# A change to a kernel

A Trainium2 kernel in raw Bass. Each change is traced through the code before it is run; then its result is given, and at the end why.

## The inputs

From the reference program:

~~~python
D_MODEL = 1024
BATCH = 1
SEQ = 1024
DEPTH = 1
EPS = 1e-6
MEM_LEN = 256
RET_HEADS = 4
RET_DK = 128
RET_DV = 128
RET_QK_WIDTH = RET_HEADS * RET_DK
RET_V_WIDTH = RET_HEADS * RET_DV
RET_CHUNK = 128
ROPE_BASE = 10000.0
S5_GROUPS = 16
S5_GROUP_DIM = 16
S5_STATE = 64
S5_WIDTH = S5_GROUPS * S5_GROUP_DIM
S5_DT_MIN = 0.001
S5_DT_MAX = 0.1
MEM_HEADS = 4
MEM_HEAD_DIM = 64
MEM_WIDTH = MEM_HEADS * MEM_HEAD_DIM
N_BRANCHES = 3
IN_SPLITS = (RET_QK_WIDTH, RET_QK_WIDTH, RET_V_WIDTH, RET_V_WIDTH, S5_WIDTH, MEM_WIDTH, N_BRANCHES * D_MODEL)
IN_COLS = sum(IN_SPLITS)
PEER_HEADS = 8
PEER_NKEYS = 128
PEER_EXPERTS = PEER_NKEYS * PEER_NKEYS
PEER_QDIM = 256
PEER_HALF = PEER_QDIM // 2
PEER_TOPK = 16
PEER_BLOCK = 128
kernel_name = "hybrid_retention_s5_memattn_peer_block"
~~~

The reference program's inputs, by name, type and shape:

~~~text
x: float32 [1, 1024, 1024]
mem: float32 [1, 256, 1024]
positions: int32 [1, 1024]
norm_mix: float32 [1, 1024]
w_in: float32 [1, 1024, 5632]
norm_mem: float32 [1, 1024]
w_mem_kv: float32 [1, 1024, 512]
s5_a_re: float32 [1, 16, 64]
s5_a_im: float32 [1, 16, 64]
s5_log_dt: float32 [1, 16]
s5_b_re: float32 [1, 16, 64, 16]
s5_b_im: float32 [1, 16, 64, 16]
s5_c_re: float32 [1, 16, 16, 64]
s5_c_im: float32 [1, 16, 16, 64]
s5_d: float32 [1, 256]
s5_w_glu: float32 [1, 256, 512]
w_branch_ret: float32 [1, 512, 1024]
w_branch_s5: float32 [1, 256, 1024]
w_branch_mem: float32 [1, 256, 1024]
w_out: float32 [1, 1024, 1024]
norm_ffn: float32 [1, 1024]
peer_w_q: float32 [1, 1024, 2048]
peer_keys: float32 [1, 8, 2, 128, 128]
peer_u: float32 [1, 16384, 1024]
peer_v: float32 [1, 16384, 1024]
norm_final: float32 [1024]
~~~

## The kernel

This version passes the check below. Parts that the changes do not touch are left out, as marked.

~~~python
import math
from contextlib import ExitStack
import numpy as np
import concourse.bass as bass
from concourse import mybir
F32 = mybir.dt.float32
BF16 = mybir.dt.bfloat16
I32 = mybir.dt.int32
U32 = mybir.dt.uint32
ALU = mybir.AluOpType
ACT = mybir.ActivationFunctionType
AX = mybir.AxisListType
P = 128
SEQ, D = 1024, 1024
TB = SEQ // P
KD = D // P
# ... lines 17 to 27 left out
def constants():
# ... lines 29 to 31 left out
    for h, g in enumerate(GAMMA):
# ... lines 33 to 37 left out
            np.tile(np.arange(P, dtype=np.float64), (P, 1)),
            np.tile(np.arange(50, dtype=np.float64), (P, 1))]
    return np.ascontiguousarray(np.concatenate(rows, 1).astype(np.float32))
C_ID, C_DEC, C_KF, C_QF, C_INV, C_IOTA, C_IOTA50 = 0, 128, 640, 644, 648, 712, 840
C_COLS = 890
def mixer_steps():
    main = [("z", ct, hf) for hf in range(2) for ct in range(4)]
    for hp in range(2):
        for tb in range(TB):
            main += [("qk", hp, tb), ("vg", hp, tb)]
    for dh in range(2):
        for br in range(3):
            main += [("gate", dh, br, tb) for tb in range(TB)]
    first = 8
    extra = {}
    def put(slot, job):
        extra.setdefault(slot, []).append(job)
    for hp in range(2):
        for tb in range(TB):
            at = 2 * (first + hp * 16 + 2 * tb)
            put(at + 4, ("turn", hp, tb))
            put(at + 6, ("score", hp, tb))
            put(at + 7, ("mix", hp, tb))
            put(at + 8, ("flip", hp, tb))
    chain = [(tb, mp) for tb in range(TB) for mp in range(2)]
    for c, (tb, mp) in enumerate(chain):
        for k, name in enumerate(("ascore", "aturn", "amix", "aflip")):
            put(2 * first + 6 + 4 * c + k, (name, tb, mp))
    for s in range(S5T):
        for hf in range(2):
            put(2 * first + 6 * s + 3 * hf, ("bu", s, hf))
            put(2 * first + 6 * s + 3 * hf + 6, ("y", s, hf))
    glu = 2 * first + 6 * S5T + 8
    put(glu, ("glu", 0))
    put(glu + 2, ("glu", 1))
    last = {}
    steps = []
    def splits(n):
# ... lines 76 to 94 stand in the diff
            steps += extra.pop(at, [])
            if at == glu + 3:
                steps += branch_rows((4, 5, 6, 7))
        if m in SPLIT_AT:
            steps += splits(SPLIT_AT[m])
        if unit == ("gate", 0, 1, 0):
            steps += branch_rows((0, 1, 2, 3))
        if unit[0] == "gate" and unit[2] == 2 and unit[3] >= 2:
            steps.append(("gturn", unit[1], unit[3] - 2))
            if unit[3] == TB - 1:
                if unit[1] == 1:
                    steps += [("gturn", 1, TB - 2), ("gturn", 1, TB - 1)]
        if unit[0] == "gate" and unit[1] == 1 and unit[2] == 0 and unit[3] < 2:
            steps.append(("gturn", 0, TB - 2 + unit[3]))
    assert not extra, extra
    steps += [("out", dh, tb) for dh in range(2) for tb in range(TB)]
    return steps
LOADS = [("z", None, ("z", 3, 1)), ("qk", 0, ("qk", 0, TB - 1)), ("vg", 0, ("vg", 0, TB - 1)),
         ("mem", None, ("mv", 1)), ("qk", 1, ("qk", 1, TB - 1)), ("vg", 1, ("vg", 1, TB - 1))]
LOADS += [("gate", (dh, br), ("gate", dh, br, TB - 1)) for dh in range(2) for br in range(3)]
LOADS += [("out", dh, ("out", dh, TB - 1)) for dh in range(2)]
LOAD_NO = {(k, a): n for n, (k, a, _) in enumerate(LOADS)}
BUFFER = [2, 0, 1, 2, 2, 0, 1, 2, 0, 1, 2, 0, 1, 2]
SPLIT_AT = {13: 4, 23: 5, 24: 6, 39: 7, 40: 8, 48: 9, 56: 10, 64: 11, 72: 12, 80: 13}
MAIN = ("z", "qk", "vg", "gate")
OWN_BANK = ("bu", "y", "split", "param")
def build_mixer(nc, ins, h_sb, mem_map):
    steps = mixer_steps()
    main_no = {s: n for n, s in enumerate([s for s in steps if s[0] in MAIN])}
    misc_no = {s: n for n, s in enumerate([s for s in steps if s[0] not in MAIN + OWN_BANK])}
    gate_no = {s: n for n, s in enumerate([s for s in steps if s[0] == "gate"])}
    bu_no = {s: n for n, s in enumerate([s for s in steps if s[0] == "bu"])}
    chain_no = {(tb, mp): 2 * tb + mp for tb in range(TB) for mp in range(2)}
    turn_no = {(hp, tb): hp * TB + tb for hp in range(2) for tb in range(TB)}
    ctx = ExitStack()
    ctx.enter_context(nc.allow_non_contiguous_dma("small parameter columns"))
    at = {k: v for k, v in mem_map.items()}
    def sb(region, name, shape, dt=F32):
        size = int(np.prod(shape[1:])) * (2 if dt == BF16 else 4)
# ... lines 134 to 136 left out
        return nc.alloc_sbuf_tensor_at(name, shape, dt, offset=off)
    def sem(name):
        return ctx.enter_context(nc.semaphore(name))
# ... lines 140 to 142 left out
    small = sb("const", "small", [P, 22, 8])
    levels = sb("const", "levels", [P, 2, 9, S5T])
    gains = sb("const", "gains", [P, 2, KD])
# ... lines 146 to 165 left out
    zhl = sb("zt", "zhl", [P, 4, TB, 2, P], BF16)
    again("zt")
    merT_hi = sb("zt", "merT_hi", [P, 4, TB, 2, P], BF16)
    memT = sb("ret", "memT", [P, KD, MEM])
    mem_x = sb("ret", "mem_x", [P, 2, D])
    again("ret")
    retT = sb("ret", "retT", [P, RH, TB, 2, P], BF16)
    bbT = sb("s5c", "bbT", [P, 2, S5T, P])
    cT = sb("s5c", "cT", [P, 2, S5T, P])
    wglu = sb("s5c", "wglu", [P, 2, 512])
    again("s5c")
    merged = sb("s5c", "merged", [P, TB, HALF])
    btab = sb("tmp", "btab", [P, 2, S5T, 16])
    rope = sb("tmp", "rope", [P, 2, TB, 64])
    bsrc = sb("tmp", "bsrc", [P, 2, S5T, P])
    btmp = sb("tmp", "btmp", [P, 2, S5T, P])
    again("tmp", 5120)
    qk = sb("tmp", "qk", [P, 2, HALF])
    vg = sb("tmp", "vg", [P, 2, HALF])
    qkr = sb("tmp", "qkr", [P, HALF])
    kdec = sb("tmp", "kdec", [P, 2, 256])
    sT = sb("tmp", "sT", [P, 256])
    ret = sb("tmp", "ret", [P, 256])
    state = sb("tmp", "state", [P, RH, P])
    pT = sb("tmp", "pT", [P, HALF])
    mo = sb("tmp", "mo", [P, P])
    junk = sb("tmp", "junk", [P, P])
    again("tmp")
    merT_lo = sb("tmp", "merT_lo", [P, 4, TB, 2, P], BF16)
    gp = sb("tmp", "gp", [P, 2, HALF])
    xr = sb("tmp", "xr", [P, 2, HALF])
    sg = sb("sg", "sg", [P, 2, HALF])
    rt = sb("sg", "rt", [P, 2, 256])
    main_ps = [ctx.enter_context(nc.psum_tensor(f"main{i}", [P, HALF], F32)) for i in range(2)]
    misc_ps = [ctx.enter_context(nc.psum_tensor(f"misc{i}", [P, HALF], F32)) for i in range(2)]
    bu_ps = [ctx.enter_context(nc.psum_tensor(f"bu{i}", [P, HALF], F32)) for i in range(2)]
    p_ps = bu_ps
    y_ps = [ctx.enter_context(nc.psum_tensor(f"y{i}", [P, HALF], F32)) for i in range(2)]
# ... lines 204 to 209 stand in the diff
    wfull_in = sem("wfull_in")
    staged = [sem(f"staged{i}") for i in range(2)]
    split_hi, split_done = sem("split_hi"), sem("split_done")
    nh_done, nl_done = sem("nh_done"), sem("nl_done")
    xr_in = [sem(f"xr_in{i}") for i in range(2)]
    sq_done = sem("sq_done")
    rs_done = sem("rs_done")
    n_ready = sem("n_ready")
    main_full, main_out = sem("main_full"), sem("main_out")
    misc_full, misc_out = sem("misc_full"), sem("misc_out")
    p_full, p_out = sem("p_full"), sem("p_out")
    bu_full, bu_out = sem("bu_full"), sem("bu_out")
    y_full = sem("y_full")
    xst_ready = sem("xst_ready")
    half_ready = sem("half_ready")
    bb_ready = sem("bb_ready")
    cneg_ready = sem("cneg_ready")
    ydu_ready = sem("ydu_ready")
    gelu_ready = sem("gelu_ready")
    exp_ready = sem("exp_ready")
    gsig_ready = sem("gsig_ready")
    lam_ready = sem("lam_ready")
    ang_ready = sem("ang_ready")
    rope_ready = sem("rope_ready")
    rot_done = sem("rot_done")
    kdec_done = sem("kdec_done")
    vgate_done = sem("vgate_done")
    ret_done = sem("ret_done")
    retraw_done = sem("retraw_done")
    sg_ready = sem("sg_ready")
    glu_tanh = sem("glu_tanh")
    merged_done = sem("merged_done")
    dchain, pchain, achain = sem("dve_step"), sem("pool_step"), sem("act_step")
    split_no = {s: n for n, s in enumerate([s for s in steps if s[0] == "split"])}
    def weights(eng, kind, arg):
        n = LOAD_NO[(kind, arg)]
        eng.wait_ge(split_done, split_no[("split", n, 3)] + 1)
        return wring[BUFFER[n]]
    def branch_weights(eng, row):
        eng.wait_ge(split_done, split_no[("split", "br", row)] + 1)
    STAGED, per = {}, [0, 0]
    for s in [s for s in steps if s[0] == "split"]:
        per[split_no[s] % 2] += 2 if s[1] != "br" and LOADS[s[1]][0] in ("qk", "vg") else 1
        STAGED[s] = 16 * per[split_no[s] % 2]
    def split_target(s):
        _, n, i = s
        if n == "br":
            return wbr[:, i, 0, :], wbr[:, i, 1, :]
        w = wring[BUFFER[n]][:, 2 * i:2 * i + 2, :, :]
        return w[:, :, 0, :], w[:, :, 1, :]
    def split_source(s):
        t = stage[:, split_no[s] % 2, :]
        return t if s[1] == "br" else t.rearrange("p (k n) -> p k n", k=2)
    def target_free(eng, s):
        _, n, i = s
        if n == "br":
            for last in (("glu", 1),) if i >= 4 else (("aflip", TB - 1, 1), ("flip", 1, TB - 1)):
                eng.wait_ge(misc_out, misc_no[last] + 1)
            return
        before = [m for m in range(n) if BUFFER[m] == BUFFER[n]]
        if before:
            done_by_pe(eng, LOADS[before[-1]][2])
        if n in (1, 2):
            done_by_pe(eng, ("xturn", TB - 1, 1))
    def done_by_pe(eng, step):
        if step[0] in MAIN:
            eng.wait_ge(main_full, main_no[step] + 1)
# ... lines 277 to 282 stand in the diff
        sp.dma_start(con[:, :], ins["consts"]).then_inc(con_in, 16)
        w_in = ins["w_in"].rearrange("(k p) n -> p k n", p=P)
        w_out = ins["w_out"].rearrange("(k p) n -> p k n", p=P)
        for tb in range(TB):
# ... lines 287 to 292 stand in the diff
            k = split_no[s]
            if k >= 2:
                sp.wait_ge(split_done, k - 1)
            dst, ready = stage[:, k % 2, :], staged[k % 2]
            _, n, i = s
            if n == "br":
                name, first = branch_name[0 if i < 4 else 4 if i < 6 else 6]
                sp.dma_start(dst, ins[name][(i - first) * P:(i - first + 1) * P, :]).then_inc(ready, 16)
                continue
            kind, arg, _ = LOADS[n]
            dst = dst.rearrange("p (k n) -> p k n", k=2)
            if kind in ("qk", "vg"):
                for j, base in enumerate((Q0, K0) if kind == "qk" else (V0, G0)):
                    sp.dma_start(dst[:, :, 256 * j:256 * j + 256],
                                 w_in[:, 2 * i:2 * i + 2, base + 256 * arg:base + 256 * arg + 256]).then_inc(ready, 8 * 2)
            elif kind == "gate":
                col = GATE0 + (1, 2, 0)[arg[1]] * D + arg[0] * HALF
                sp.dma_start(dst, w_in[:, 2 * i:2 * i + 2, col:col + HALF]).then_inc(ready, 16)
            else:
                sp.dma_start(dst, w_out[:, 2 * i:2 * i + 2, arg * HALF:(arg + 1) * HALF]).then_inc(ready, 16)
            if s == ("split", 2, 3):
                done_by_pe(sp, ("z", 3, 1))
                sp.dma_start(wfull[:, :, :], ins["w_mem_kv"].rearrange("(k p) n -> p k n", p=P)).then_inc(wfull_in, 16)
        for n in range(2 * TB):
            dh, tb = divmod(n, TB)
            if n >= 2:
# ... lines 319 to 340 stand in the diff
            i.then_inc(pchain, 1)
            chain += 1
            pool.wait_ge(pchain, chain)
        link(pool.memset(stat[:, 32:48], -0.5))
        def root(n):
            pool.wait_ge(sq_done, n + 1)
            link(pool.tensor_scalar(stat[:, n:n + 1], stat[:, n:n + 1], 1.0 / D, EPS, ALU.mult, ALU.add))
            pool.tensor_tensor(stat[:, 16 + n:17 + n], stat[:, n:n + 1], stat[:, 32:33], ALU.pow).then_inc(rs_done, 1)
        for n in range(TB):
            root(n)
        for n, (_, tb, kh) in enumerate([s for s in steps if s[0] == "xturn"]):
            pool.wait_ge(nh_done, n + 1)
            pool.tensor_tensor(nhl[:, 4 * kh:4 * kh + 4, tb, 1, :], nT[:, 4 * kh:4 * kh + 4, tb * P:(tb + 1) * P],
                               nhl[:, 4 * kh:4 * kh + 4, tb, 0, :], ALU.subtract).then_inc(nl_done, 1)
        root(TB)
        root(TB + 1)
        pool.wait_ge(rope_ready, 2)
        def rotate(hp, tb):
            n = turn_no[(hp, tb)]
            pool.wait_ge(main_out, main_no[("qk", hp, tb)] + 1)
            if n >= 1:
                done_by_pe(pool, ("turn", *divmod(n - 1, TB)))
                pool.wait_ge(kdec_done, n)
            src = qk[:, n % 2, :].rearrange("p (h c d) -> p h c d", h=4, c=2)
            dst = qkr[:, :].rearrange("p (h c d) -> p h c d", h=4, c=2)
            cos = rope[:, 0, tb, :].unsqueeze(1).to_broadcast([P, 4, 64])
            sin = rope[:, 1, tb, :].unsqueeze(1).to_broadcast([P, 4, 64])
            t = [rt[:, i, :].rearrange("p (h d) -> p h d", h=4) for i in range(2)]
            pool.tensor_tensor(dst[:, :, 0, :], src[:, :, 0, :], cos, ALU.mult)
            pool.tensor_tensor(dst[:, :, 1, :], src[:, :, 0, :], sin, ALU.mult)
            pool.tensor_tensor(t[0], src[:, :, 1, :], sin, ALU.mult)
            link(pool.tensor_tensor(t[1], src[:, :, 1, :], cos, ALU.mult))
            pool.tensor_tensor(dst[:, :, 0, :], dst[:, :, 0, :], t[0], ALU.subtract)
            pool.tensor_tensor(dst[:, :, 1, :], dst[:, :, 1, :], t[1], ALU.add).then_inc(rot_done, 1)
        def gate_value(hp, tb):
            n = turn_no[(hp, tb)]
            pool.wait_ge(gsig_ready, n + 1)
            pool.wait_ge(main_out, main_no[("vg", hp, tb)] + 1)
            th = sg[:, n % 2, 0:256]
            link(pool.tensor_scalar(th, th, 1.0, 0.5, ALU.add, ALU.mult))
            g = vg[:, n % 2, 256:512]
            pool.tensor_tensor(g, g, th, ALU.mult).then_inc(vgate_done, 1)
        def normed(hp, tb):
            n = turn_no[(hp, tb)]
            pool.wait_ge(retraw_done, 2 * n + 2)
            s2, s3 = stat[:, 48:50], stat[:, 50:52]
            link(pool.tensor_scalar(s2, s2, 1.0 / RD, EPS, ALU.mult, ALU.add))
            link(pool.tensor_tensor(s3, s2, stat[:, 32:34], ALU.pow))
            g = vg[:, n % 2, 256:512]
            link(pool.tensor_tensor(g.rearrange("p (h d) -> p h d", h=2), g.rearrange("p (h d) -> p h d", h=2),
                                    s3.unsqueeze(2).to_broadcast([P, 2, P]), ALU.mult))
            pool.tensor_tensor(ret[:, :], ret[:, :], g, ALU.mult).then_inc(ret_done, 1)
        for s in steps:
            if s[0] == "qk":
                rotate(s[1], s[2])
            if s[0] == "vg":
                gate_value(s[1], s[2])
            if s[0] == "mix":
                normed(s[1], s[2])
            if s[0] == "gate" and s[2] > 0:
                _, dh, br, tb = s
                n = gate_no[s]
                pool.wait_ge(p_out, n + 1)
                pool.tensor_tensor(merged[:, tb, :], merged[:, tb, :], gp[:, n % 2, :], ALU.add).then_inc(merged_done, 1)
    @block.scalar
    def _(act):
        chain = 0
        def link(i):
            nonlocal chain
            i.then_inc(achain, 1)
            chain += 1
            act.wait_ge(achain, chain)
        def squares(n, src):
            act.activation(prod_x[:, n % 2, :], src, ACT.Square, accum_out=stat[:, n:n + 1]).then_inc(sq_done, 1)
        prod_x = stage
        for tb in range(TB):
            act.wait_ge(x_in[tb], 16)
            if tb >= 2:
# ... lines 419 to 430 stand in the diff
            act.wait_ge(ang_ready, 2)
            act.activation(sm(S_SIN), sm(S_T1), ACT.Sin).then_inc(lam_ready, 1)
            act.activation(sm(S_COS), sm(S_T2), ACT.Sin).then_inc(lam_ready, 1)
            act.wait_ge(rope_ready, 1)
# ... lines 435 to 441 stand in the diff
                act.wait_ge(staged[k % 2], STAGED[s])
                act.activation(split_target(s)[0], split_source(s), ACT.Copy).then_inc(split_hi, 1)
            if s[0] == "xturn":
                _, tb, kh = s
                act.wait_ge(misc_out, misc_no[s] + 1)
                act.activation(nhl[:, 4 * kh:4 * kh + 4, tb, 0, :], nT[:, 4 * kh:4 * kh + 4, tb * P:(tb + 1) * P],
                               ACT.Copy).then_inc(nh_done, 1)
            if s[0] in MAIN:
                m = main_no[s]
                act.wait_ge(main_full, m + 1)
                src = main_ps[m % 2][:, :]
            if s[0] == "z":
                _, ct, hf = s
                act.activation(zT[:, ct, hf * HALF:(hf + 1) * HALF], src, ACT.Copy).then_inc(main_out, 1)
            elif s[0] == "qk":
                n = turn_no[(s[1], s[2])]
                if n >= 2:
                    act.wait_ge(rot_done, n - 1)
                if n == 0:
                    done_by_pe(act, ("bturn", S5T - 2))
                act.activation(qk[:, n % 2, :], src, ACT.Copy).then_inc(main_out, 1)
            elif s[0] == "vg":
                n = turn_no[(s[1], s[2])]
                if n >= 2:
                    done_by_pe(act, ("mix", *divmod(n - 2, TB)))
                    act.wait_ge(ret_done, n - 1)
                    act.wait_ge(vgate_done, n - 1)
                act.activation(sg[:, n % 2, 0:256], src[:, 256:512], ACT.Tanh, scale=0.5).then_inc(gsig_ready, 1)
                act.activation(vg[:, n % 2, :], src, ACT.Copy).then_inc(main_out, 1)
            elif s[0] == "gate":
                n = gate_no[s]
                if n >= 2:
                    act.wait_ge(p_out, n - 1)
                else:
                    act.wait_ge(vgate_done, 2 * TB)
                act.activation(sg[:, n % 2, :], src, ACT.Tanh, scale=0.5).then_inc(main_out, 1)
            elif s[0] == "turn":
                _, hp, tb = s
# ... lines 480 to 508 left out
            elif s[0] == "glu":
                hf = s[1]
                done_by_pe(act, s)
                for o, ps in enumerate((misc_ps[misc_no[s] % 2], bu_ps[1])):
                    act.activation(zT[:, o, hf * HALF:(hf + 1) * HALF], ps[:, :], ACT.Tanh, scale=0.5).then_inc(glu_tanh, 1)
    @block.tensor
    def _(pe):
# ... lines 516 to 531 left out
        for s in steps:
            k = s[0]
            if k == "xturn":
                _, tb, kh = s
                ps = free(s)
                pe.wait_ge(n_ready, tb + 1)
                for i in range(4):
                    mm = pe.transpose(ps[:, i * P:(i + 1) * P], xs[:, tb, (4 * kh + i) * P:(4 * kh + i + 1) * P], ident)
                mm.then_inc(misc_full, 1)
            elif k == "mturn":
                _, mt, kh = s
                ps = free(s)
                pe.wait_ge(n_ready, TB + mt + 1)
                for i in range(4):
                    mm = pe.transpose(ps[:, i * P:(i + 1) * P], mem_x[:, mt, (4 * kh + i) * P:(4 * kh + i + 1) * P], ident)
                mm.then_inc(misc_full, 1)
            elif k == "bturn":
                ps = free(s)
                pe.wait_ge(bb_ready, 1)
                for i in range(4):
                    mm = pe.transpose(ps[:, i * P:(i + 1) * P], bsrc[:, i // 2, s[1] + i % 2, :], ident)
                mm.then_inc(misc_full, 1)
            elif k == "z":
# ... lines 555 to 558 left out
                pe.wait_ge(misc_out, misc_no[("xturn", 4 * hf + 3, 1)] + 1)
# ... lines 560 to 669 left out
            elif k == "y":
# ... lines 671 to 675 left out
                for c in range(2):
                    mm = pe.matmul(y_ps[hf][:, :], cT[:, c, st, :], ysc[:, hf, c, :],
                                   start=st % 4 == 0 and c == 0, stop=st % 4 == 3 and c == 1)
                mm.then_inc(y_full, 1)
            elif k == "glu":
# ... lines 681 to 685 left out
                for bank, col in ((ps, 2), (bu_ps[1], 3), (bu_ps[0], 0), (y_ps[hf], 1)):
                    for c in range(2):
                        mm = pe.matmul(bank[:, :], wglu[:, c, col * P:(col + 1) * P],
# ... lines 689 to 711 left out
            elif k == "gturn":
                _, dh, tb = s
                ps = free(s)
                pe.wait_ge(merged_done, dh * 2 * TB + TB + tb + 1)
                for i in range(4):
                    mm = pe.transpose(ps[:, i * P:(i + 1) * P], merged[:, tb, i * P:(i + 1) * P], ident)
                mm.then_inc(misc_full, 1)
            elif k == "out":
                _, dh, tb = s
                w = weights(pe, "out", dh)
                ps = free(s)
                pe.wait_ge(misc_out, misc_no[("gturn", 1, TB - 1)] + 1)
                for kd in range(KD):
                    src = merT_lo if kd < 4 else merT_hi
                    mm = three(ps[:, :], lambda i: src[:, kd % 4, tb, i, :], lambda i: w[:, kd, i, :],
                               kd == 0, kd == KD - 1)
                mm.then_inc(misc_full, 1)
    @block.vector
    def _(dve):
        chain = 0
        def link(i):
            nonlocal chain
            i.then_inc(dchain, 1)
            chain += 1
            dve.wait_ge(dchain, chain)
        sm = lambda k: small[:, k, :]
        tt, ts, stt = dve.tensor_tensor, dve.tensor_scalar, dve.scalar_tensor_tensor
        def reduced(dst_sin, dst_cos, ang, tmp):
            link(ts(tmp, ang, 1.0 / (2.0 * math.pi), MAGIC, ALU.mult, ALU.add))
            link(ts(tmp, tmp, -MAGIC, None, ALU.add))
            link(stt(dst_sin, tmp, -TWO_PI_HI, ang, ALU.mult, ALU.add))
            link(stt(dst_sin, tmp, -TWO_PI_MID, dst_sin, ALU.mult, ALU.add))
            link(stt(dst_sin, tmp, -TWO_PI_LO, dst_sin, ALU.mult, ALU.add))
            link(ts(dst_sin, dst_sin, PI_BELOW, -PI_BELOW, ALU.min, ALU.max))
            link(stt(dst_cos, dst_sin, -1.0, dst_sin, ALU.mult, ALU.max))
            return ts(dst_cos, dst_cos, -1.0, math.pi / 2, ALU.mult, ALU.add)
        def norm(tb):
# ... lines 749 to 760 stand in the diff
            link(tt(ang, pos, inv, ALU.mult))
            reduced(rope[:, 1, :, :], rope[:, 0, :, :], ang, tmp).then_inc(rope_ready, 1)
            dve.wait_ge(rope_ready, 1)
            dve.wait_ge(lam_ready, 4)
            link(tt(sm(S_LRE), sm(S_MAG), sm(S_COS), ALU.mult))
            link(tt(sm(S_LIM), sm(S_MAG), sm(S_SIN), ALU.mult))
            link(ts(sm(S_LRE), sm(S_LRE), -1.0, None, ALU.add))
            link(tt(sm(S_T0), sm(S_ARE), sm(S_ARE), ALU.mult))
            link(tt(sm(S_T3), sm(S_AIM), sm(S_AIM), ALU.mult))
            link(tt(sm(S_DEN), sm(S_T0), sm(S_T3), ALU.add))
            link(dve.reciprocal(sm(S_DEN), sm(S_DEN)))
            link(tt(sm(S_T0), sm(S_LRE), sm(S_ARE), ALU.mult))
            link(tt(sm(S_T3), sm(S_LIM), sm(S_AIM), ALU.mult))
            link(tt(sm(S_T0), sm(S_T0), sm(S_T3), ALU.add))
            link(tt(sm(S_CR), sm(S_T0), sm(S_DEN), ALU.mult))
            link(tt(sm(S_T0), sm(S_LIM), sm(S_ARE), ALU.mult))
# ... lines 777 to 782 stand in the diff
            re, im, t0, t1 = bsrc[:, 0, :, :], bsrc[:, 1, :, :], btmp[:, 0, :, :], btmp[:, 1, :, :]
            tt(t0, im, ci, ALU.mult)
            link(tt(t1, re, ci, ALU.mult))
            tt(re, re, cr, ALU.mult)
            link(tt(im, im, cr, ALU.mult))
            tt(re, re, t0, ALU.subtract)
            tt(im, im, t1, ALU.add).then_inc(bb_ready, 1)
            dve.wait_ge(c_in, 48)
            ts(cT[:, 1, :, :], cT[:, 1, :, :], -1.0, None, ALU.mult).then_inc(cneg_ready, 1)
            dve.tensor_copy(levels[:, 0, 0, :], sm(S_COS))
            link(dve.tensor_copy(levels[:, 1, 0, :], sm(S_SIN)))
            for k in range(8):
                cn, sn, c2, s2 = levels[:, 0, k, :], levels[:, 1, k, :], levels[:, 0, k + 1, :], levels[:, 1, k + 1, :]
                tt(sm(S_T0), sn, sn, ALU.mult)
                tt(sm(S_T1), cn, sn, ALU.mult)
                link(tt(c2, cn, cn, ALU.mult))
                tt(c2, c2, sm(S_T0), ALU.subtract)
                link(ts(s2, sm(S_T1), 2.0, None, ALU.mult))
            dve.memset(btab[:, 0, :, 0:1], 1.0)
            link(dve.memset(btab[:, 1, :, 0:1], 0.0))
            for k in range(4):
                n = 1 << k
                cn = levels[:, 0, k, :].unsqueeze(2).to_broadcast([P, S5T, n])
                sn = levels[:, 1, k, :].unsqueeze(2).to_broadcast([P, S5T, n])
                c, s_, t0, t1 = btab[:, 0, :, 0:n], btab[:, 1, :, 0:n], btmp[:, 0, :, 0:n], btmp[:, 1, :, 0:n]
                tt(t0, s_, sn, ALU.mult)
                tt(t1, c, sn, ALU.mult)
                tt(btab[:, 0, :, n:2 * n], c, cn, ALU.mult)
                link(tt(btab[:, 1, :, n:2 * n], s_, cn, ALU.mult))
                tt(btab[:, 0, :, n:2 * n], btab[:, 0, :, n:2 * n], t0, ALU.subtract)
                link(tt(btab[:, 1, :, n:2 * n], btab[:, 1, :, n:2 * n], t1, ALU.add))
            for m in range(2):
                dve.wait_ge(rs_done, TB + m + 1)
                ts(mem_x[:, m, :], mem_x[:, m, :], stat[:, 24 + m:25 + m], None, ALU.mult).then_inc(n_ready, 1)
        def tables(st):
            if st:
                dve.wait_ge(xst_ready, 2 * st)
            else:
                done_by_pe(dve, ("z", 3, 1))
                dve.wait_ge(nl_done, 2 * TB)
            c, s_ = tab[:, 0, :], tab[:, 1, :]
            link(dve.tensor_copy(tab[:, :, 0:16], btab[:, :, st, :]))
            for k in range(4, 9):
                n = 1 << k
                cn, sn = levels[:, 0, k, st:st + 1], levels[:, 1, k, st:st + 1]
                tmp_c, tmp_s = prod[:, 0, 0:n], prod[:, 1, 0:n]
                ts(tmp_c, s_[:, 0:n], sn, None, ALU.mult)
                link(ts(tmp_s, c[:, 0:n], sn, None, ALU.mult))
                stt(c[:, n:2 * n], c[:, 0:n], cn, tmp_c, ALU.mult, ALU.subtract)
                link(stt(s_[:, n:2 * n], s_[:, 0:n], cn, tmp_s, ALU.mult, ALU.add))
        def pair_out(hi, lo, src, factor=None):
            if factor is None:
                link(dve.tensor_copy(hi, src))
                return tt(lo, src, hi, ALU.subtract)
            link(ts(hi, src, factor, None, ALU.mult))
            return stt(lo, src, factor, hi, ALU.mult, ALU.subtract)
        def copy_out(s, dst, cols=HALF):
# ... lines 840 to 846 stand in the diff
            if k in ("xturn", "mturn"):
                n = misc_no[s]
                _, b, kh = s
                if k == "xturn" and kh == 0 and b + 1 < TB:
                    norm(b + 1)
                dve.wait_ge(misc_full, n + 1)
                dst = (nT if k == "xturn" else memT)[:, 4 * kh:4 * kh + 4, b * P:(b + 1) * P]
# ... lines 854 to 860 stand in the diff
                hi, lo = split_target(s)
                tt(lo, split_source(s), hi, ALU.subtract).then_inc(split_done, 1)
            elif k == "bturn":
                n = misc_no[s]
                dve.wait_ge(misc_full, n + 1)
                dve.tensor_copy(bbT[:, :, s[1]:s[1] + 2, :],
                                misc_ps[n % 2][:, :].rearrange("p (c s q) -> p c s q", c=2, s=2)).then_inc(misc_out, 1)
            elif k == "mk":
                n = misc_no[s]
                link(dve.memset(kmT[:, s[1], :, :], 0.0))
                dve.wait_ge(misc_full, n + 1)
                for h in range(2):
                    rows = slice(h * MD, (h + 1) * MD)
                    i = dve.tensor_copy(kmT[rows, s[1], h, :], misc_ps[n % 2][rows, 0:MEM])
                i.then_inc(misc_out, 1)
            elif k == "mv":
                copy_out(s, vm[:, s[1], :], 256)
            elif k == "turn":
                _, hp, tb = s
                n = turn_no[(hp, tb)]
                if n >= 2:
                    done_by_pe(dve, ("mix", *divmod(n - 2, TB)))
                copy_out(s, qkT[:, n % 2, :])
            elif k == "score":
                _, hp, tb = s
                n = turn_no[(hp, tb)]
                if n:
                    done_by_pe(dve, ("mix", *divmod(n - 1, TB)))
                dve.wait_ge(misc_full, misc_no[s] + 1)
                dec = con[:, C_DEC + 2 * hp * P:C_DEC + (2 * hp + 2) * P]
                tt(sT[:, :], misc_ps[misc_no[s] % 2][:, 0:256], dec, ALU.mult).then_inc(misc_out, 1)
            elif k == "mix":
                _, hp, tb = s
                n = turn_no[(hp, tb)]
                dve.wait_ge(misc_full, misc_no[s] + 1)
                ps = misc_ps[misc_no[s] % 2]
                dve.wait_ge(retraw_done, 2 * n + 2)
# ... lines 898 to 937 left out
            elif k == "bu":
# ... lines 939 to 953 left out
                mag = small[:, S_MAG, st:st + 1].to_broadcast([P, HALF])
                for c2 in range(2):
                    init = 0.0 if hf == 0 else small[:, S_CN + c2, 1:2]
# ... lines 957 to 965 left out
                if hf == 0:
                    cn, sn = levels[:, 0, 0, st:st + 1], levels[:, 1, 0, st:st + 1]
                    xr_, xi_ = ysc[:, 0, 0, HALF - 1:HALF], ysc[:, 0, 1, HALF - 1:HALF]
                    tt(small[:, S_T0, 0:1], xi_, sn, ALU.mult)
                    link(tt(small[:, S_T1, 0:1], xr_, sn, ALU.mult))
                    stt(small[:, S_CN, 1:2], xr_, cn, small[:, S_T0, 0:1], ALU.mult, ALU.subtract)
                    link(stt(small[:, S_SN, 1:2], xi_, cn, small[:, S_T1, 0:1], ALU.mult, ALU.add))
            elif k == "y" and s[1] % 4 == 3:
# ... lines 974 to 976 left out
                stt(u, u, small[:, S_D, ct:ct + 1], y_ps[hf][:, :], ALU.mult, ALU.add).then_inc(ydu_ready, 1)
            elif k == "glu":
# ... lines 979 to 983 left out
                for o, bank in enumerate((bu_ps[0], y_ps[hf])):
# ... lines 985 to 1036 left out
def build_scores(nc, ins, h_sb, xh, xl, s_sb, mem_map):
    ctx = ExitStack()
    at = dict(mem_map)
    def sb(region, name, shape, dt=F32):
        size = int(np.prod(shape[1:])) * (2 if dt == BF16 else 4)
# ... lines 1042 to 1044 left out
        return nc.alloc_sbuf_tensor_at(name, shape, dt, offset=off)
    def sem(name):
        return ctx.enter_context(nc.semaphore(name))
# ... lines 1048 to 1058 left out
    par_in, keys_in = sem("par2_in"), sem("keys_in")
    wq_in = [sem(f"wq_in{i}") for i in range(2)]
    sq_done, rs_done, xn_ready = sem("sq2_done"), sem("rs2_done"), sem("xn_ready")
# ... lines 1062 to 1066 left out
    turns = [(tb, kh) for tb in range(TB) for kh in range(2)]
    block = ctx.enter_context(nc.Block())
    @block.sync
    def _(sp):
        sp.dma_start(ident[:, :], ins["consts"][:, 0:P]).then_inc(par_in, 16)
        sp.dma_start(gain[:, :], ins["norm_ffn"]).then_inc(par_in, 16)
        w = ins["peer_w_q"].rearrange("(k p) n -> p k n", p=P)
        for n in range(HC // 2):
            if n >= 2:
                sp.wait_ge(q_full, 4 * (n - 1))
            sp.dma_start(wq[n % 2][:, :, :], w[:, :, n * 256:(n + 1) * 256]).then_inc(wq_in[n % 2], 16)
            if n == 0:
                sp.dma_start(keys[:, :, :], ins["peer_keys"]).then_inc(keys_in, 16)
    @block.gpsimd
    def _(pool):
        pool.memset(stat[:, 32:33], -0.5).then_inc(half_set, 1)
        pool.wait_ge(half_set, 1)
        for tb in range(TB):
            pool.wait_ge(sq_done, tb + 1)
# ... lines 1086 to 1088 left out
        for n, (tb, kh) in enumerate(turns):
            pool.wait_ge(hi_done, n + 1)
            part = (slice(None), slice(4 * kh, 4 * kh + 4), slice(tb * P, (tb + 1) * P))
            pool.tensor_tensor(xl[part], xnT[part], xh[part], ALU.subtract).then_inc(lo_done, 1)
    @block.scalar
    def _(act):
        for tb in range(TB):
            if tb >= 2:
                act.wait_ge(sq_done, tb - 1)
            act.activation(junk[:, tb % 2, :], h_sb[:, tb, :], ACT.Square, accum_out=stat[:, tb:tb + 1]).then_inc(sq_done, 1)
        for n, (tb, kh) in enumerate(turns):
            act.wait_ge(turned_out, n + 1)
            part = (slice(None), slice(4 * kh, 4 * kh + 4), slice(tb * P, (tb + 1) * P))
# ... lines 1102 to 1110 left out
    def _(pe):
        pe.wait_ge(par_in, 32)
        for n, (tb, kh) in enumerate(turns):
# ... lines 1114 to 1116 left out
            for i in range(4):
                mm = pe.transpose(misc_ps[n % 2][:, i * P:(i + 1) * P],
                                  xn[:, tb % 2, (4 * kh + i) * P:(4 * kh + i + 1) * P], ident[:, :])
# ... lines 1120 to 1149 left out
    def _(dve):
        dve.wait_ge(par_in, 32)
# ... lines 1152 to 1157 left out
        for n, (tb, kh) in enumerate(turns):
            if kh == 0 and tb + 1 < TB:
                norm(tb + 1)
            dve.wait_ge(turned, n + 1)
            dve.tensor_tensor(xnT[:, 4 * kh:4 * kh + 4, tb * P:(tb + 1) * P],
                              misc_ps[n % 2][:, :].rearrange("p (k t) -> p k t", k=4),
                              gain[:, 4 * kh:4 * kh + 4].unsqueeze(2).to_broadcast([P, 4, P]),
# ... lines 1165 to 1172 left out
def build_hidden(nc, ins, xh, xl, s_sb, g_dram, w_dram, mem_map):
    ctx = ExitStack()
    at = dict(mem_map)
    def sb(region, name, shape, dt=F32):
        size = int(np.prod(shape[1:])) * (2 if dt == BF16 else 4)
# ... lines 1178 to 1180 left out
        return nc.alloc_sbuf_tensor_at(name, shape, dt, offset=off)
    def sem(name):
        return ctx.enter_context(nc.semaphore(name))
# ... lines 1184 to 1214 left out
    par_in, iota_ready, one_ready = sem("par3_in"), sem("iota_ready"), sem("one_ready")
# ... lines 1216 to 1227 left out
    def _(sp):
        sp.dma_start(con[:, :], ins["consts"][:, C_IOTA:C_COLS]).then_inc(par_in, 16)
        sp.dma_start(ident[:, :], ins["consts"][:, 0:P]).then_inc(par_in, 16)
        with sp.Fori(0, CH // 2) as i:
            for u in range(2):
                sp.wait_ge(u_ready, 2 * i + u + 1)
                sp.dma_start(u_in[u][:, :, :], ins["peer_u"][2 * i + u]).then_inc(u_loaded[u], 16)
# ... lines 1235 to 1290 left out
    def _(pe):
# ... lines 1292 to 1294 left out
        pe.wait_ge(par_in, 32)
# ... lines 1296 to 1330 left out
    def _(dve):
        tt, ts = dve.tensor_tensor, dve.tensor_scalar
        dve.wait_ge(par_in, 32)
# ... lines 1334 to 1414 left out
def build_output(nc, ins, h_sb, g_dram, w_dram, out, mem_map):
    ctx = ExitStack()
    at = dict(mem_map)
    def sb(region, name, shape, dt=F32):
        size = int(np.prod(shape[1:])) * (2 if dt == BF16 else 4)
# ... lines 1420 to 1422 left out
        return nc.alloc_sbuf_tensor_at(name, shape, dt, offset=off)
    def sem(name):
        return ctx.enter_context(nc.semaphore(name))
# ... lines 1426 to 1434 left out
    gain_in = sem("gain4_in")
# ... lines 1436 to 1440 left out
    sq_done, rs_done, y_ready = sem("sq4_done"), sem("rs4_done"), sem("y_ready")
# ... lines 1442 to 1447 left out
    def _(sp):
        sp.dma_start(gain[:, :], ins["norm_final"].partition_broadcast(P)).then_inc(gain_in, 16)
        with sp.Fori(0, NG // 2) as i:
            for b in range(2):
                q = 2 * i + b
                sp.wait_ge(alo_made, CG * q + CG)
                sp.wait_ge(vlo_made, CG * q + CG)
                sp.dma_start(v_sb[b][:, :, :], ins["peer_v"][bass.ds(CG * q, CG)].rearrange("c p n -> p c n")).then_inc(loaded[b], 16)
                sp.dma_start(g_sb[b][:, :, :], g_dram[bass.ds(CG * q, CG)].rearrange("c p n -> p c n")).then_inc(loaded[b], 16)
                sp.dma_start(w_sb[b][:, :, :, :].rearrange("p g c t -> p g (c t)"),
                             w_dram[:, :, bass.ds(CG * q, CG), :].rearrange("g p c t -> p g (c t)")).then_inc(loaded[b], 16)
        for tb in range(TB):
            sp.wait_ge(y_ready, tb + 1)
            sp.dma_start(out[tb * P:(tb + 1) * P, :], h_sb[:, tb, :]).then_inc(stored, 16)
        sp.wait_ge(stored, 16 * TB)
    @block.gpsimd
    def _(pool):
# ... lines 1465 to 1474 left out
        for tb in range(TB):
            pool.wait_ge(sq_done, tb + 1)
# ... lines 1477 to 1480 left out
    def _(act):
# ... lines 1482 to 1491 left out
        for tb in range(TB):
# ... lines 1493 to 1495 left out
            if tb >= 4:
                act.wait_ge(sq_done, tb - 3)
            act.activation(v_sb[0][:, tb % 4, :], h_sb[:, tb, :], ACT.Square, accum_out=stat[:, tb:tb + 1]).then_inc(sq_done, 1)
# ... lines 1499 to 1517 left out
    def _(dve):
# ... lines 1519 to 1544 left out
        dve.wait_ge(gain_in, 16)
        for tb in range(TB):
# ... lines 1547 to 1565 left out
def build_program(nc, ins, out):
# ... lines 1567 to 1572 left out
    build_mixer(nc, ins, h_sb, MIX_MAP)
    build_scores(nc, ins, h_sb, xh, xl, s_sb, SCORE_MAP)
    build_hidden(nc, ins, xh, xl, s_sb, g_dram, w_dram, HIDDEN_MAP)
    build_output(nc, ins, h_sb, g_dram, w_dram, out, OUT_MAP)
def columns(a):
    return a.reshape(-1, P).T
def s5_blocks(a):
    out = np.zeros((P, S5T, P), a.dtype)
    for group in range(a.shape[0]):
# ... lines 1582 to 1585 left out
def layout(a):
    g = {n: a[n][0] for n in ("x", "mem", "w_in", "w_mem_kv", "s5_w_glu", "w_branch_ret", "w_branch_s5",
                              "w_branch_mem", "w_out", "peer_w_q")}
    g["norm_final"] = a["norm_final"]
    for n in ("positions", "norm_mix", "norm_mem", "norm_ffn", "s5_d"):
        g[n] = columns(a[n][0])
    for n in ("s5_a_re", "s5_a_im"):
        g[n] = columns(a[n][0].reshape(-1))
    g["s5_log_dt"] = columns(np.repeat(a["s5_log_dt"][0], 64))
    for n in ("s5_b_re", "s5_b_im"):
        g[n] = s5_blocks(a[n][0])
    for n in ("s5_c_re", "s5_c_im"):
# ... lines 1598 to 1603 left out
def kernel(**inputs):
# ... lines 1605 to 1608 left out
    ins = {n: nc.dram_tensor("in_" + n, v.shape, mybir.dt.from_np(v.dtype), kind="ExternalInput").ap()
           for n, v in arrays.items()}
    out = nc.dram_tensor("out", [SEQ, D], F32, kind="ExternalOutput").ap()
    build_program(nc, ins, out)
    r = run_bass_kernel_spmd(nc, [{"in_" + n: v for n, v in arrays.items()}], core_ids=[0])
    return r.results[0]["out"].reshape(1, SEQ, D)
~~~

## The check

Each version is built for the chip and then run in the instruction-level simulator with its race detector on. The run must end, and the outputs must be finite and agree with the reference within bounds. A version can fail by a data race, a semaphore race, a deadlock, NaN or inf, wrong values, a read of memory that it has not written, or a refusal by the build. The simulator fills memory that was never written with NaN and refuses most reads of bytes that still belong to an earlier tile.

## Change 1, to the kernel above

~~~diff
--- before.py
+++ after.py
@@ -76,19 +76,20 @@
         return [("split", n, i) for i in range(4)]
     def branch_rows(rows):
         return [("split", "br", i) for i in rows]
-    steps += [("xturn", tb, kh) for tb in range(4) for kh in range(2)]
+    steps += [("xturn", tb, kh) for tb in range(4) for kh in range(2)] + [("param", 0)]
     for m, unit in enumerate(main):
         steps.append(unit)
-        if m < 4:
-            steps += [("xturn", 4 + m, kh) for kh in range(2)]
+        steps += [("xturn", tb, kh) for tb in {1: (4,), 2: (5, 6), 3: (7,)}.get(m, ()) for kh in range(2)]
         if m == 3:
             steps += splits(1)
         if m == 4:
-            steps += [("param",)]
+            steps += [("param", 1)]
+        if m == 5:
+            steps += splits(2)
+        if m == 6:
             steps += [("mturn", mt, kh) for mt in range(2) for kh in range(2)]
-        if m == 5:
+        if m == 7:
             steps += [("bturn", s) for s in range(0, S5T, 2)]
-            steps += splits(2)
         if m == 9:
             steps += [("mk", 0), ("mk", 1), ("mv", 0), ("mv", 1)]
         for at in (2 * m, 2 * m + 1):
@@ -204,6 +205,7 @@
     x_in = [sem(f"x_in{i}") for i in range(TB)]
     con_in = sem("con_in")
     par_in = sem("par_in")
+    gain_in = sem("gain_in")
     b_in = sem("b_in")
     c_in = sem("c_in")
     mem_in = sem("mem_in")
@@ -277,6 +279,8 @@
         else:
             eng.wait_ge(misc_full, misc_no[step] + 1)
     SC = {"ct": 0, "ln": 1}
+    (S_ARE, S_AIM, S_LDT, S_DT, S_MAG, S_TH, S_COS, S_SIN, S_LRE, S_LIM, S_DEN, S_CR, S_CI,
+     S_T0, S_T1, S_T2, S_T3, S_D, S_POS, S_CN, S_SN, S_POSI) = range(22)
     block = ctx.enter_context(nc.Block())
     @block.sync
     def _(sp):
@@ -287,6 +291,16 @@
             if tb == TB // 2:
                 sp.dma_start(wfull[:, :, :], w_in[:, :, U0:U0 + HALF]).then_inc(wfull_in, 16)
             sp.dma_start(xs[:, tb, :], ins["x"][tb * P:(tb + 1) * P, :]).then_inc(x_in[tb], 16)
+            if tb == 1:
+                for k, name in ((S_ARE, "s5_a_re"), (S_AIM, "s5_a_im"), (S_LDT, "s5_log_dt"), (S_D, "s5_d")):
+                    sp.dma_start(small[:, k, 0:ins[name].shape[1]], ins[name]).then_inc(par_in, 16)
+                sp.dma_start(small[:, S_POSI, :].bitcast(I32), ins["positions"]).then_inc(par_in, 16)
+        sp.dma_start(mem_x[:, :, :], ins["mem"].rearrange("(b p) n -> p b n", p=P)).then_inc(mem_in, 16)
+        for k, name in enumerate(("s5_b_re", "s5_b_im")):
+            sp.dma_start(bsrc[:, k, :, :], ins[name]).then_inc(b_in, 16)
+        for k, name in enumerate(("s5_c_re", "s5_c_im")):
+            sp.dma_start(cT[:, k, :, :], ins[name]).then_inc(c_in, 16)
+        sp.dma_start(wglu[:, :, :], ins["s5_w_glu"].rearrange("(k p) n -> p k n", p=P)).then_inc(c_in, 16)
         sp.wait_ge(sq_done, TB)
         branch_name = {0: ("w_branch_ret", 0), 4: ("w_branch_s5", 4), 6: ("w_branch_mem", 6)}
         for s in [s for s in steps if s[0] == "split"]:
@@ -319,22 +333,10 @@
                 sp.wait_ge(misc_out, misc_no[("out", *divmod(n - 2, TB))] + 1)
             sp.dma_start(xr[:, n % 2, :],
                          ins["x"][tb * P:(tb + 1) * P, dh * HALF:(dh + 1) * HALF]).then_inc(xr_in[n % 2], 16)
-    (S_ARE, S_AIM, S_LDT, S_DT, S_MAG, S_TH, S_COS, S_SIN, S_LRE, S_LIM, S_DEN, S_CR, S_CI,
-     S_T0, S_T1, S_T2, S_T3, S_D, S_POS, S_CN, S_SN, S_POSI) = range(22)
     @block.gpsimd
     def _(pool):
-        for k, name in ((S_ARE, "s5_a_re"), (S_AIM, "s5_a_im"), (S_LDT, "s5_log_dt"), (S_D, "s5_d")):
-            n = ins[name].shape[1]
-            pool.dma_start(small[:, k, 0:n], ins[name]).then_inc(par_in, 16)
-        pool.dma_start(small[:, S_POSI, :].bitcast(I32), ins["positions"]).then_inc(par_in, 16)
         for k, name in enumerate(("norm_mix", "norm_mem")):
-            pool.dma_start(gains[:, k, :], ins[name]).then_inc(par_in, 16)
-        pool.dma_start(mem_x[:, :, :], ins["mem"].rearrange("(b p) n -> p b n", p=P)).then_inc(mem_in, 16)
-        for k, name in enumerate(("s5_b_re", "s5_b_im")):
-            pool.dma_start(bsrc[:, k, :, :], ins[name]).then_inc(b_in, 16)
-        for k, name in enumerate(("s5_c_re", "s5_c_im")):
-            pool.dma_start(cT[:, k, :, :], ins[name]).then_inc(c_in, 16)
-        pool.dma_start(wglu[:, :, :], ins["s5_w_glu"].rearrange("(k p) n -> p k n", p=P)).then_inc(c_in, 16)
+            pool.dma_start(gains[:, k, :], ins[name]).then_inc(gain_in, 16)
         chain = 0
         def link(i):
             nonlocal chain
@@ -419,12 +421,14 @@
                 act.wait_ge(sq_done, tb - 1)
             squares(tb, xs[:, tb, :])
         sm = lambda k: small[:, k, :]
-        def parameters():
+        def memory_squares():
             act.wait_ge(mem_in, 16)
+            act.wait_ge(rope_ready, 1)
             for m in range(2):
                 act.activation(btmp[:, m, :, :].rearrange("p s q -> p (s q)"), mem_x[:, m, :], ACT.Square,
                                accum_out=stat[:, TB + m:TB + m + 1]).then_inc(sq_done, 1)
-            act.wait_ge(par_in, 16 * 7)
+        def parameters():
+            act.wait_ge(par_in, 16 * 5)
             act.activation(sm(S_DT), sm(S_LDT), ACT.Exp).then_inc(lam_ready, 1)
             act.wait_ge(ang_ready, 1)
             act.activation(sm(S_MAG), sm(S_T0), ACT.Exp).then_inc(lam_ready, 1)
@@ -435,7 +439,7 @@
             act.activation(rope[:, :, :, :], rope[:, :, :, :], ACT.Sin).then_inc(rope_ready, 1)
         for s in steps:
             if s[0] == "param":
-                parameters()
+                (parameters, memory_squares)[s[1]]()
             if s[0] == "split":
                 k = split_no[s]
                 target_free(act, s)
@@ -749,12 +753,10 @@
             dve.wait_ge(rs_done, tb + 1)
             ts(xs[:, tb, :], xs[:, tb, :], stat[:, 16 + tb:17 + tb], None, ALU.mult).then_inc(n_ready, 1)
         def parameters():
-            dve.wait_ge(lam_ready, 1)
             tt(sm(S_T0), sm(S_ARE), sm(S_DT), ALU.mult).then_inc(ang_ready, 1)
             link(tt(sm(S_TH), sm(S_AIM), sm(S_DT), ALU.mult))
             reduced(sm(S_T1), sm(S_T2), sm(S_TH), sm(S_T3)).then_inc(ang_ready, 1)
             link(dve.tensor_copy(sm(S_POS), sm(S_POSI).bitcast(I32)))
-            dve.wait_ge(sq_done, TB + 2)
             ang, tmp = btmp[:, 0, :, 0:64], btmp[:, 1, :, 0:64]
             inv = con[:, C_INV:C_INV + 64].unsqueeze(1).to_broadcast([P, TB, 64])
             pos = sm(S_POS).unsqueeze(2).to_broadcast([P, TB, 64])
@@ -777,6 +779,8 @@
             link(tt(sm(S_T3), sm(S_LRE), sm(S_AIM), ALU.mult))
             link(tt(sm(S_T0), sm(S_T0), sm(S_T3), ALU.subtract))
             link(tt(sm(S_CI), sm(S_T0), sm(S_DEN), ALU.mult))
+        def input_matrices():
+            dve.wait_ge(sq_done, TB + 2)
             dve.wait_ge(b_in, 32)
             cr = sm(S_CR).unsqueeze(2).to_broadcast([P, S5T, P])
             ci = sm(S_CI).unsqueeze(2).to_broadcast([P, S5T, P])
@@ -840,7 +844,7 @@
             n = misc_no[s]
             dve.wait_ge(misc_full, n + 1)
             dve.tensor_copy(dst, misc_ps[n % 2][:, 0:cols]).then_inc(misc_out, 1)
-        dve.wait_ge(par_in, 16 * 7)
+        dve.wait_ge(gain_in, 16 * 2)
         norm(0)
         for s in steps:
             k = s[0]
@@ -854,7 +858,7 @@
                 g = gains[:, 0 if k == "xturn" else 1, 4 * kh:4 * kh + 4].unsqueeze(2).to_broadcast([P, 4, P])
                 tt(dst, misc_ps[n % 2][:, :].rearrange("p (k t) -> p k t", k=4), g, ALU.mult).then_inc(misc_out, 1)
             elif k == "param":
-                parameters()
+                (parameters, input_matrices)[s[1]]()
             elif k == "split":
                 n = split_no[s]
                 dve.wait_ge(split_hi, n + 1)
~~~

### Trace

1. The hunks, in order.
   - `mixer_steps`: `("param",)` becomes `("param", 0)` after the first eight `xturn` steps, and `("param", 1)` at m=4. Later `xturn` steps are spread over m=1,2,3. `splits(2)` is now at m=5, `mturn` at m=6, `bturn` at m=7.
   - A new semaphore `gain_in`.
   - The `S_*` names move above the block.
   - SP takes the parameter loads (`small`, `par_in`) after x block 1, then `mem_x`, `bsrc`, `cT` and `wglu`.
   - Pool keeps only the two `gains` loads, on `gain_in`.
   - ACT splits into `parameters` (par_in 80) and `memory_squares` (mem_in 16, rope_ready 1).
   - DVE `parameters` loses `wait_ge(lam_ready, 1)` and `wait_ge(sq_done, TB + 2)`. The latter moves to the new `input_matrices`.
   - The DVE start waits gain_in 32 in place of par_in 112.
   - Both engines dispatch on `s[1]`.

2. Step order. Are the transposes ready for each z? m=0..3 are z with hf=0, needing `("xturn", 3, 1)`, which precedes all main steps. m=4 is the first hf=1 and needs `("xturn", 7, 1)`. Blocks 4, then 5 and 6, then 7 come after m=1, 2 and 3, so all 16 precede m=4. `misc_no`, the pool's `enumerate` over `xturn` and `norm(b + 1)` all follow the same order tb=0..7. At xturn (3,0) DVE runs `norm(4)`, so `n_ready` reaches 5 before block 4 is turned. The order is consistent.

3. Semaphore counts of the moved loads. `par_in`: four named loads plus positions give 5 x 16 = 80, and ACT waits `16 * 5`. `gain_in`: 2 x 16 = 32, and DVE waits `16 * 2`. `b_in` 32 and `c_in` 48 still match `wait_ge(b_in, 32)` and `wait_ge(c_in, 48)`. `mem_in` is 16. Each wait asks for the full total of its semaphore, so no partial sum can meet one early. The moved `S_*` names are defined before SP's function uses them.

4. Waits that left with removed lines on DVE. Old: `par_in` 112 before `norm(0)` covered `small` and `gains` for DVE. New: only `gain_in` covers `gains`; no printed DVE line waits for `par_in`. The next cover would be `lam_ready` 1, incremented by ACT's `act.activation(sm(S_DT), sm(S_LDT), ACT.Exp)` after its own `par_in` wait, but the diff removes that wait too. DVE `parameters` now starts with
   `tt(sm(S_T0), sm(S_ARE), sm(S_DT), ALU.mult).then_inc(ang_ready, 1)`.
   This reads S_DT, written by ACT, and S_ARE, written by an SP DMA. Does some other chain order them?

5. The candidate chains. DVE just before `("param", 0)` handles xturn (3,1), n=7: it waits `misc_full` 8, then increments `misc_out` to 8. PE's `misc_full` depends on `n_ready` and `misc_out`, and `rs_done` depends on ACT's x squares, all earlier than ACT's Exp. On ACT, `("xturn", 3, 1)` comes before `("param", 0)` and does `act.wait_ge(misc_out, misc_no[s] + 1)`, that is 8, then the `nhl` copy, then the `par_in` wait, then Exp. So Exp can only start after DVE's xturn-7 output, while DVE goes directly on to the multiply. ACT's first wait for DVE's multiply, `ang_ready` 1, comes after Exp. Neither direction is ordered: DVE's read of S_DT and ACT's write of S_DT are concurrent.

6. Which comes first in time? DVE proceeds right after its `misc_out` increment. ACT still has to wake, copy 512 elements per partition into `nhl`, and run Exp. The Trainium skill puts an ACTIVATE at about 0.83 ns per element plus a fixed cost, and a table switch at about 2.7 µs more if needed. DVE's multiply therefore reads S_DT before Exp writes it, and the bytes of `small[:, S_DT, :]` hold NaN then, as no earlier write to that row is printed. The following `tt(sm(S_TH), sm(S_AIM), sm(S_DT), ...)` waits for nothing of ACT's either. S_T0 would carry NaN into S_MAG.

7. Is the DMA side ordered too? S_ARE, S_AIM and positions land by SP's DMAs on `par_in`. SP issues them after x block 1, and DVE by this point has consumed x blocks 0 to 4. The Trainium skill says only the full completion count means that a DMA's data has landed, and that two DMAs through the same engine are not ordered. The only printed wait on `par_in` is ACT's, and its result does not reach DVE before `lam_ready`, now unwaited until `dve.wait_ge(lam_ready, 4)`. So DVE reads S_ARE with no wait on `par_in` before it.

8. Does the later `lam_ready` 4 repair this? It comes after the rope arithmetic, which also reads S_POSI with no `par_in` wait. S_T0 and S_TH were already formed, so it cannot. It does meet its count: Exp of S_DT, Exp of S_MAG, Sin and Cos give 4, with `ang_ready` 1 and 2 coming from DVE. There is no cycle there.

9. `btmp` reuse. DVE uses `btmp` columns 0:64 for `ang` and `tmp`; ACT's `memory_squares` overwrites all of it. ACT waits `rope_ready` 1, which DVE raises on the last instruction of the chained `reduced`. DVE's `input_matrices` waits `sq_done` 10 before writing t0 and t1. This hand-over is closed both ways.

10. Memory norm. ACT squares `mem_x` at `("param", 1)` after all `xturn` copies. Pool's `root(TB)` waits `sq_done` 9 after its sixteen subtractions, then `rs_done` 9 and 10 release DVE's `mem_x` scaling inside `input_matrices`, before `mturn` at m=6. `bturn` at m=7 waits `bb_ready`, incremented earlier in `input_matrices`. No deadlock appears.

11. SP order. The new loads precede `sp.wait_ge(sq_done, TB)` and wait for nothing. Their targets `mem_x`, `bsrc`, `cT` and `wglu` were loaded at the kernel's start before as well, from Pool. `splits(2)` at m=5 still follows `splits(1)` at m=3, and both targets wait for `("xturn", TB - 1, 1)`, now after m=3. Nothing here fails.

12. Weighing. The missing `lam_ready` 1 leaves DVE's first parameter multiply unordered against ACT's Exp write of S_DT. The lack of order holds on every schedule, so the race detector should report it at or near that multiply. NaN through S_T0 and S_MAG is the secondary consequence, and a never-written read is the nearest alternative label. The forecast is failure by a data race on `small`.

Verdict before the run: it fails with a data race (chance of passing: 3 in 100).

### Result

The version read memory that it had not written, or went out of bounds.

~~~text
RuntimeError: Attempt to read data for sbuf tensor small_54 (id: 11) accessed memory that's uninitialized
~~~

## Trying a fix

Steps 4 to 6 found this fault: the uninitialized read of `small_54` is the DVE multiply of `S_ARE` by `S_DT`, reached before ACT's Exp. A repair must make DVE wait for `lam_ready` 1, which also passes on ACT's `par_in` 80, covering step 7's loads.

~~~diff
--- before.py
+++ after.py
@@ -754,4 +754,5 @@
             ts(xs[:, tb, :], xs[:, tb, :], stat[:, 16 + tb:17 + tb], None, ALU.mult).then_inc(n_ready, 1)
         def parameters():
+            dve.wait_ge(lam_ready, 1)
             tt(sm(S_T0), sm(S_ARE), sm(S_DT), ALU.mult).then_inc(ang_ready, 1)
             link(tt(sm(S_TH), sm(S_AIM), sm(S_DT), ALU.mult))
~~~

ACT raises `lam_ready` only after its `par_in` 80 wait and the Exp, so the multiply, the positions copy and the later `S_D` reads all follow their data. No cycle arises: ACT needs `misc_out` 8 before the Exp, which DVE has raised by then. The remaining risk is a second fault hidden by the first, such as the `con` table read without a nearby wait, or an overlap in regions whose lines are left out. Chance of passing: 87 in 100.

The patched version passed the check.

The passing run bears out the missing wait as the fault; the patched version was not run on a chip. The patch cures it: the multiply needs both Exp's output and the loaded rows. It takes back one removed line and leaves the new step order, SP's loads and the split `param` steps. `dve.wait_ge(par_in, 16 * 5)` alone would not cover S_DT. The message names only the tensor, so S_DT as the refused row stays an inference.

## Why change 1 failed

The deciding rule: the read of an operand has to be ordered after its write, for instance by a wait for the writer's increment or by a chain of waits that includes it. Before the change two lines protected the multiply: `dve.wait_ge(lam_ready, 1)`, and, for the loaded rows, `dve.wait_ge(par_in, 16 * 7)` before `norm(0)`.

A chip could be harmed: the Trainium skill's overview says the engines run in parallel and synchronize only through semaphores, so the multiply could take stale bytes.

The trace in hindsight. Step 12 went wrong, not the search. It ranked the missing order first, because "the race detector should report it at or near that multiply", and put the never-written read behind it as "the nearest alternative label".

That the detector would speak before the memory check was assumed. The stated check refuses a read of memory that was not written, and by step 6's own timing the read came first: ACT still had a copy and Exp to do.

Step 6 also let the value run on as NaN into S_MAG; the refused read stops the run before that. As for step 7's loaded rows, in the patched version `lam_ready` 1 carries ACT's `par_in` wait. The recounted totals, 80, 32 and `sq_done` 10, hold.

To carry over. When a change deletes a consumer's wait, look for another chain that orders each operand's writers before the read. If none is left and the first-ever write is likely to come after the read, forecast an unwritten read ahead of a data race.
